# A change to a kernel

A Trainium2 kernel in Tile. Each change is traced through the code before it is run; then its result is given, and at the end why.

## The inputs

From the reference program:

~~~python
D_MODEL = 2048
BATCH = 1
SEQ = 512
DEPTH = 1
GRID_W = 64
MIX_DIM = D_MODEL
CONV_DIM = MIX_DIM // 2
NA_HEADS = 16
NA_HEAD_DIM = 64
NA_DIM = NA_HEADS * NA_HEAD_DIM
CONV_K = 31
WIN_H = 8
WIN_W = 16
IN_COLS = 2 * CONV_DIM + 3 * NA_DIM
D_FF = 5632
FFN_K = 3
EPS = 1e-6
kernel_name = "hybrid_conformer_conv_natten_convffn"
_drawn_inputs = setup_inputs
def setup_inputs(seed: int = 0) -> dict:
    key = jax.random.key(seed)
    ks = jax.random.split(key, 18)
    L = DEPTH
    def nrm(k, shape, scale):
        return jax.random.normal(k, shape, jnp.float32) * scale
    return {
        "x": nrm(ks[0], (BATCH, SEQ, D_MODEL), 1.0),
        "attn_norm_g": 1.0 + nrm(ks[1], (L, D_MODEL), 0.02),
        "w_in": nrm(ks[2], (L, D_MODEL, IN_COLS), D_MODEL ** -0.5),
        "conv_dw_w": nrm(ks[3], (L, CONV_K, CONV_DIM), CONV_K ** -0.5),
        "conv_dw_b": nrm(ks[4], (L, CONV_DIM), 0.02),
        "conv_ln_g": 1.0 + nrm(ks[5], (L, CONV_DIM), 0.02),
        "conv_ln_b": nrm(ks[6], (L, CONV_DIM), 0.02),
        "rpb": nrm(ks[7], (L, NA_HEADS, 2 * WIN_H - 1, 2 * WIN_W - 1), 0.1),
        "conv_out_g": 1.0 + nrm(ks[8], (L, CONV_DIM), 0.02),
        "na_out_g": 1.0 + nrm(ks[9], (L, NA_DIM), 0.02),
        "w_out": nrm(ks[10], (L, MIX_DIM, D_MODEL), MIX_DIM ** -0.5),
        "ffn_norm_g": 1.0 + nrm(ks[11], (L, D_MODEL), 0.02),
        "w_up": nrm(ks[12], (L, D_MODEL, 2 * D_FF), D_MODEL ** -0.5),
        "ffn_dw_w": nrm(ks[13], (L, FFN_K, 2 * D_FF), FFN_K ** -0.5),
        "ffn_dw_b": nrm(ks[14], (L, 2 * D_FF), 0.02),
        "w_down": nrm(ks[15], (L, D_FF, D_MODEL), D_FF ** -0.5),
        "final_norm_g": 1.0 + nrm(ks[16], (D_MODEL,), 0.02),
    }
def setup_inputs(seed=0):
    import zlib
    import numpy as np
    out = dict(_drawn_inputs(seed))
    spreads = {}
    factors = {'conv_dw_b': 2.711,
     'conv_ln_g': 4.234,
     'conv_ln_b': 4.912,
     'conv_out_g': 5.575,
     'na_out_g': 5.259,
     'ffn_norm_g': 5.03,
     'ffn_dw_b': 5.051,
     'final_norm_g': 2.902}
    for name, (base, spread) in spreads.items():
        noise = np.random.default_rng([zlib.crc32(name.encode()), seed]).standard_normal(out[name].shape)
        drawn = base * np.exp(spread * noise) if base else spread * noise
        out[name] = __import__('jax').numpy.asarray(drawn.astype(out[name].dtype))
    for name, factor in factors.items():
        out[name] = (out[name] * factor).astype(out[name].dtype)
    return out
~~~

## The kernel

This version passes the check below. Parts that the changes do not touch are left out, as marked.

~~~python
from contextlib import ExitStack, contextmanager, nullcontext
import numpy as np
import concourse.bass as bass
import concourse.tile as tile
from concourse import mybir
from concourse.masks import make_identity
from concourse._compat import with_exitstack
F32 = mybir.dt.float32
F32R = mybir.dt.float32r
AF = mybir.ActivationFunctionType
ALU = mybir.AluOpType
AX = mybir.AxisListType
P = 128
D = 2048
S = 512
GW = 64
CONV = 1024
HEADS = 16
DH = 64
NA = 1024
CK = 31
WH = 8
WW = 16
FF = 5632
EPS = 1e-6
KD = D // P
NC_ = CONV // P
NP_ = HEADS // 2
NF = FF // P
U = 8
PAD = CK // 2
HG = 8
NB = GW // HG
QUADS = ((1, 2), (3, 4)), ((5, 6), (7, 0))
SLOTS = 3 * DH
TURNS = (((0, 1, 5, 1, 0), (1, 1, 5, 1, 0)), ((0, 0, 0, 1, 1), (1, 0, 0, 2, 1)), ((2, 0, 1, 3, 1), (3, 0, 2, 3, 2)),
         ((4, 0, 4, 2, 3), (5, 1, 0, 2, 5)), ((4, 1, 0, 1, 5), (5, 0, 5, 1, 4)), ((6, 1, 1, 3, 5), (7, 1, 2, 2, 6)))
H = S // 2
NK = NF // 2
KEEP = 4
NT = 75
NR = 9
AHEAD = 3
FAR = 8
NW = 4
WARM = 8
ROWS = 4
SOONER = 100
TAPS = 4
NEG = -1.0e30
TURN = (3, 2, 4, 5, 1, 0, 6)
FIRST = (3, 2, 5, 0)
TURN2 = (3, 0, 4, 1, 2, 6, 5)
Q = D // 2 // S
TAIL = 4
ROW = 2048
ORDER = "aaaaVVqaqaqaqaqqqq"
NORM_AT = 5
LATER = (5, 6)
RA_AFTER = 5
PCOLS = [("g1", KD), ("dww", NC_ * CK), ("dwb", NC_), ("lng", NC_), ("lnb", NC_), ("cog", NC_),
         ("nag", NC_), ("g2", KD), ("fww", 2 * NF * 3), ("fwb", 2 * NF)]
POFF = {}
_o = 0
for _n, _w in PCOLS:
    POFF[_n] = _o
    _o += _w
NPAR = _o
@with_exitstack
def layer(ctx: ExitStack, tc: tile.TileContext, xT, xg, xn, xw, w_0, w_in, w_v, w_out, w_up, w_down, par, tab, g3, out):
    nc = tc.nc
    consts = ctx.enter_context(tc.tile_pool(name="consts", bufs=1))
    wpool = ctx.enter_context(tc.tile_pool(name="w", bufs=3))
    tp = ctx.enter_context(tc.tile_pool(name="t", bufs=NT))
    sm = ctx.enter_context(tc.tile_pool(name="sm", bufs=2))
    dram = ctx.enter_context(tc.tile_pool(name="dram", bufs=1, space=bass.MemoryType.DRAM))
    psm = ctx.enter_context(tc.tile_pool(name="psm", bufs=3, space=bass.MemoryType.PSUM))
    psa = ctx.enter_context(tc.tile_pool(name="psa", bufs=1, space=bass.MemoryType.PSUM))
    @contextmanager
    def shifted(by):
        at = tc.cur_priority
        tc.cur_priority = max(at + by, 0)
        yield
        tc.cur_priority = at + (tc.cur_priority - max(at + by, 0))
    def t2(name, dt=F32):
        return tp.tile([P, S], dt, tag="t2k", name=name)
    def t4(shape, name):
        return wpool.tile(shape, F32, tag="raw", name=name, bufs=NR)
    prm = consts.tile([P, NPAR], F32, name="prm")
    g1 = consts.tile([P, KD], F32, name="g1")
    def pc(name, i):
        o = POFF[name] + i
        return prm[:, o:o + 1]
    ones_r = consts.tile([P, P], F32R, name="ones")
# ... lines 95 to 98 left out
    ps = psm.tile([P, S], F32, tag="mm", name="warm")
    for _ in range(WARM):
        nc.tensor.matmul(ps[:, :P], ones, ones, start=True, stop=True)
    ident = consts.tile([P, P], F32, name="ident")
    make_identity(nc, ident)
    def raw_unit(src, n):
        raw = t4([P, U * P], "raw")
        return raw, nc.sync.dma_start(raw[:, :n], src)
    def parts(raw, n):
        hi = wpool.tile([P, U * P], F32R, tag="whi", name="whi", bufs=NW)
        lo = wpool.tile([P, U * P], F32R, tag="wlo", name="wlo", bufs=NW)
        with tc.issue_after(copies.pop().ins) if copies else nullcontext():
            i = nc.scalar.activation(hi[:, :n], raw[:, :n], AF.Copy)
        j = nc.vector.tensor_sub(lo[:, :n], raw[:, :n], hi[:, :n].bitcast(F32))
        with tc.issue_after(j.ins), shifted(600):
            for _ in range(min(len(taps), TAPS)):
                taps.pop(0)()
        return hi, lo, i, j
    def unit(src, n):
        return parts(raw_unit(src, n)[0], n)[:2]
    tight, taps, copies = [], [], []
    def group(ps, ws, ms, first, last):
        for k, ((hi, _, wk), (mh, ml)) in enumerate(zip(ws, ms)):
            hi = hi[:, wk * P:(wk + 1) * P]
            nc.tensor.matmul(ps, hi, mh, start=first and k == 0, stop=False)
            nc.tensor.matmul(ps, hi, ml, start=False, stop=False)
        for k, ((_, lo, wk), (mh, _)) in enumerate(zip(ws, ms)):
            i = nc.tensor.matmul(ps, lo[:, wk * P:(wk + 1) * P], mh, start=False, stop=last and k == len(ws) - 1)
        return i
    steps, asteps = [], []
    def tick(behind):
        for todo in (steps, asteps):
            while todo:
                try:
                    with tc.issue_after(behind.ins):
                        next(todo[0])
                    break
                except StopIteration:
                    todo.pop(0)
    plan, made = [], []
    def weights():
        at = weights.at
        weights.at += 1
        for i in range(at, min(at + 1 + FAR, len(plan))):
            if i in sums:
                sums.pop(i)()
        while len(made) < min(at + 1 + AHEAD, len(plan)):
            made.append(plan[len(made)]())
        return made[at]
    weights.at = 0
    sums = {}
    A11, A12, A21, A22 = range(4)
    wsum = {c: [dram.tile([P, U * P], F32, name=f"ws{c}_{k}") for k in range(NK)] for c in (1, 2, 4, 6)}
    jobs = [(c, k) for c in (1, 4, 2, 6) for k in range(NK)]
    open_job = []
    def behind(i, ins):
        tc.add_manual_dep(i.ins, ins.ins.name,
                          mybir.DependencyInfo(mybir.DependencyClass.Sync, mybir.DependencyReason.DATA),
                          reason="behind")
    def sum_ahead(ins):
        job = jobs.pop(0) if jobs else None
        if job:
            c, k = job
            a = {1: w_down[k, A22], 2: w_down[k, A21], 4: wsum[1][k], 6: wsum[4][k]}[c]
            behind(nc.gpsimd.dma_start(wsum[c][k], a), ins)
        if open_job:
            c, k = open_job.pop()
            nc.gpsimd.dma_start(wsum[c][k], w_down[k, {1: A21, 2: A11, 4: A11, 6: A12}[c]], accum_op=ALU.add,
                                max_dma_last_dim=ROW)
        if job:
            open_job.append(job)
    def split(src, g, name):
        h, l = t2(name + "h", F32R), t2(name + "l", F32R)
        nc.scalar.activation(h, src, AF.Copy, scale=g)
        nc.vector.scalar_tensor_tensor(l, src, g, h.bitcast(F32), op0=ALU.mult, op1=ALU.subtract)
        return h, l
    def sum_sq(acc, src, first, to=slice(0, S)):
        if first:
            nc.scalar.activation(acc, src, AF.Square)
        else:
            q = t2("sq")[:, to]
            nc.scalar.activation(q, src, AF.Square)
            nc.vector.tensor_add(acc, acc, q)
    def stat():
        if where:
            return psa.tile([P, S], F32, tag="tr", name="st", bufs=2)
        return psa.tile([P, 2, S], F32, tag="sc", name="st")[:, 0]
    where = []
    def root_steps(sums, n, name, bank=None, keep=None):
        v, r, y = (sm.tile([P, S // P], F32, tag="rs" + c, name="rs" + c) for c in "vry")
        h = sm.tile([P, S // P], F32R, tag="rsh", name="rsh")
        nc.vector.tensor_scalar(v, sums, 1.0 / n, EPS, op0=ALU.mult, op1=ALU.add)
        nc.scalar.activation(r, v, AF.Sqrt)
        nc.vector.tensor_mul(y, r, r)
        nc.vector.tensor_add(y, y, v)
        nc.vector.reciprocal(y, y)
        nc.vector.scalar_tensor_tensor(y, y, 2.0, r, op0=ALU.mult, op1=ALU.mult)
        nc.vector.tensor_copy(h, y)
        nc.vector.tensor_sub(v, y, h.bitcast(F32))
        if keep is not None:
            nc.vector.tensor_copy(keep, y)
        dg = [t2("dg", F32R) for _ in range(2)]
        for d, x in zip(dg, (h.bitcast(F32), v)):
            for i in range(S // P):
                nc.vector.tensor_scalar(d[:, i * P:(i + 1) * P], ident, x[:, i:i + 1], None, op0=ALU.mult)
        yield
        ps = bank() if bank else stat()
        for i in range(2):
            nc.tensor.matmul(ps, ones_r, dg[i], start=i == 0, stop=i == 1)
        res = t2(name)
        nc.scalar.activation(res, ps, AF.Copy)
        return res
    def rsqrt_steps(acc, n, name, bank=None):
        ps = stat()
        for i in range(S // P):
            nc.tensor.matmul(ps[:, i:i + 1], acc[:, i * P:(i + 1) * P], ones[:, 0:1], start=True, stop=True)
        return (yield from root_steps(ps[:, :S // P], n, name, bank))
    xs, x1 = [], []
    pin = tc.keep_in_program_order
    def split_x(k, x, g=None):
        h, l = t2("xh", F32R), t2("xl", F32R)
        g = (g1 if g is None else g)[:, k:k + 1]
        pin(nc.scalar.activation(h, x, AF.Copy, scale=g))
        pin(nc.vector.scalar_tensor_tensor(l, x, g, h.bitcast(F32), op0=ALU.mult, op1=ALU.subtract))
        xs.append((h, l))
    def piece(k0, k1):
        n = 3 * (k1 - k0) * P
        raw, i = raw_unit(w_0[:, 3 * k0 * P:3 * k1 * P], n)
        pin(i)
        w = parts(raw, n)
        for i in w[2:]:
            pin(i)
        pieces.append((k0, k1, [w[0]], w[1]))
    squares = sm.tile([P, S // P, 2], F32, tag="ss", name="ss")
    def square(t, i):
        x = t4([P, D // 2], "xn")
        pin(nc.sync.dma_start(x, xn[t * P:(t + 1) * P, i * D // 2:(i + 1) * D // 2]))
        pin(nc.scalar.activation(x, x, AF.Square, accum_out=squares[:, t, i:i + 1]))
    pieces, early = [], []
    todo = [(t, i) for t in range(S // P) for i in range(2)]
    for k in range(ROWS):
        n = 3 * P
        both = t4([P, S + n + KD], "xw")
        m = S + n + (0 if k else KD)
        pin(nc.sync.dma_start(both[:, :m], xw[k][:, :m]))
        x, raw, lo = both[:, :S], both[:, S:S + n], t2("wel", F32R)[:, :n]
        if k:
            split_x(k, x)
            his = [t2("weh", F32R)[:, :n]]
            pin(nc.scalar.activation(his[0], raw, AF.Copy))
        else:
            his = [t2("weh", F32R)[:, :P], t2("weh", F32R)[:, P:n]]
            h, l = t2("xh", F32R), t2("xl", F32R)
            g = both[:, S + n:S + n + 1]
            pin(nc.scalar.activation(h[:, :H], x[:, :H], AF.Copy, scale=g))
            pin(nc.vector.tensor_copy(his[0], raw[:, :P]))
            pin(nc.vector.tensor_scalar(h[:, H:], x[:, H:], g, None, op0=ALU.mult))
            pin(nc.scalar.activation(his[1], raw[:, P:], AF.Copy))
            pin(nc.vector.tensor_copy(g1, both[:, S + n:]))
            pin(nc.vector.scalar_tensor_tensor(l, x, g, h.bitcast(F32), op0=ALU.mult, op1=ALU.subtract))
            xs.append((h, l))
        o = 0
        for h in his:
            to = slice(o, o + h.shape[-1])
            pin(nc.vector.tensor_sub(lo[:, to], raw[:, to], h.bitcast(F32)))
            o = to.stop
        pieces.append((k, k + 1, his, lo))
    for p in range(ROWS // 2, KD // 2):
        x = t4([P, 2 * S], "x")
        pin(nc.sync.dma_start(x, xg[p]))
        for k in range(2):
            split_x(2 * p + k, x[:, k * S:(k + 1) * S])
        piece(2 * p, 2 * p + 2)
        if p > 2:
            square(*todo.pop(0))
    for u in range(2):
        raw, i = raw_unit(w_in[1, :, u * U * P:(u + 1) * U * P], U * P)
        pin(i)
        early.append(raw)
        while len(todo) > 2 * (1 - u):
            square(*todo.pop(0))
    last = pin(nc.sync.dma_start(prm, par))
    for i in range(6):
        plan.append(lambda i=i: parts(early[i - 4], U * P)[:2] if i > 3 else None)
    a_, q_, v_ = iter(range(NC_)), iter(range(NP_)), iter(range(2))
    for step in ORDER:
        if step == "V":
            half = next(v_)
            for u in range(KD // 2):
                plan.append(lambda half=half, u=u: unit(w_v[half, u], U * P))
            continue
        i = next(a_ if step == "a" else q_)
        for n in ((NC_ + i, i) if step == "a" else (2 * NC_ + j * NP_ + i for j in range(2))):
            for u in range(KD // U):
                plan.append(lambda n=n, u=u: unit(w_in[n, :, u * U * P:(u + 1) * U * P], U * P))
    del plan[6:14]
    for half in range(2):
        for d in range(KD):
            plan.append(lambda half=half, d=d: unit(w_out[half, d], U * P))
    rstd, late = [], []
    rstd_t = consts.tile([P, S // P], F32, name="rstdt")
    def stats1():
        for _ in range(2):
            yield
        sums = sm.tile([P, S // P], F32, tag="s1", name="s1")
        nc.vector.tensor_reduce(sums, squares, axis=AX.X, op=ALU.add)
        rstd.append((yield from root_steps(sums, D, "rstd1", keep=rstd_t)))
    steps.append(stats1())
    def project(n):
        ps = psm.tile([P, S], F32, tag="mm", name="pj")
        for u in range(KD // U):
            w = weights()
            m = group(ps, [(*w, k) for k in range(U)], xs[u * U:(u + 1) * U], u == 0, u == KD // U - 1)
            behind_unit(m)
        return ps
    def behind_unit(m):
        tick(m)
        if weights.at > 6 and weights.at % 2:
            sum_ahead(m)
        while late:
            late.pop()()
    vs = []
    def project_v(half):
        if half:
            banks = [psm.tile([P, S], F32, tag="mm", name="pv") for _ in range(3)]
            banks.append(psa.tile([P, S], F32, tag="po", name="pv"))
        else:
            two = psa.tile([P, 2, S], F32, tag="sc", name="pv")
            banks = [psa.tile([P, S], F32, tag="tr", name="pv", bufs=2) for _ in range(2)] + [two[:, 0], two[:, 1]]
        for u in range(KD // 2):
            w = weights()
            last = u == KD // 2 - 1
            todo = [(x, l, k, c) for x, l in ((0, 0), (1, 0), (0, 1)) for k in range(2) for c in range(S // P)]
            if last:
                todo.sort(key=lambda a: a[3])
            for x, l, k, c in todo:
                m = nc.tensor.matmul(banks[c], xs[2 * u + k][x][:, c * P:(c + 1) * P], w[l][:, k * S:(k + 1) * S],
                                     start=u == x == l == k == 0, stop=last and l == k == 1)
            behind_unit(m)
        vs.append([])
        for c, ps in enumerate(banks):
            vs[-1].append(t2("v"))
            if c % 2:
                nc.vector.tensor_scalar(vs[-1][c], ps, rstd_t[:, c:c + 1], None, op0=ALU.mult)
            else:
                nc.scalar.activation(vs[-1][c], ps, AF.Copy, scale=rstd_t[:, c:c + 1])
    def grid(t):
        return t.rearrange("p (r g c) -> p g r c", g=NB, r=WH)
    def blocks(t):
        return t.rearrange("p (g r c) -> p g r c", g=NB, r=WH)
    ys, ypair, gate = [], [], []
    def glu(i):
        pg = gate.pop() if gate else project(NC_ + i)
        pv = project(i)
        late.append(lambda: gated(i, pg, pv))
    def first_glu():
        three = [psa.tile([P, S], F32, tag="tr", name="pj", bufs=2) for _ in range(2)]
        three.append(psm.tile([P, S], F32, tag="mm", name="pj"))
        for n, (k0, k1, his, lo) in enumerate(pieces):
            hi = [h[:, o:o + P] for h in his for o in range(0, h.shape[-1], P)]
            if n > 5:
                weights()
            for k in range(k0, k1):
                for x in range(2):
                    for i, ps in enumerate(three):
                        nc.tensor.matmul(ps, hi[3 * (k - k0) + i], xs[k][x], start=k == x == 0, stop=False)
            for k in range(k0, k1):
                for i, ps in enumerate(three):
                    o = (3 * (k - k0) + i) * P
                    m = nc.tensor.matmul(ps, lo[:, o:o + P], xs[k][0], start=False, stop=k == KD - 1)
            if n > 5:
                tick(m)
        gate.append(three[2])
        gated(0, *three[:2])
    def gated(i, pg, pv):
        g = t2("gate")
        nc.vector.tensor_mul(g, pg, rstd[0])
        nc.scalar.activation(g, g, AF.Sigmoid)
        nc.vector.tensor_mul(g, g, rstd[0])
        h = t2("ch")
        nc.vector.tensor_mul(grid(h), blocks(pv), blocks(g))
        if i % 2 == 0:
            ypair.append(t4([P, 2, S], "y"))
        y = ypair[-1][:, i % 2]
        def tap(j):
            o = POFF["dww"] + i * CK + j
            a, b = max(PAD - j, 0), S + min(PAD - j, 0)
            if j == PAD:
                nc.vector.tensor_scalar(y, h, prm[:, o:o + 1], pc("dwb", i), op0=ALU.mult, op1=ALU.add)
            else:
                nc.vector.scalar_tensor_tensor(y[:, a:b], h[:, a + j - PAD:b + j - PAD], prm[:, o:o + 1], y[:, a:b],
                                               op0=ALU.mult, op1=ALU.add)
        taps.extend(lambda j=j: tap(j) for j in [PAD] + [j for j in range(CK) if j != PAD])
        ys.append(y)
    ma, ra = [], []
    def group_a():
        yield
        while taps:
            yield
        acc = t2("acc")
        nc.vector.tensor_add(acc, ys[0], ys[1])
        for i in range(2, NC_):
            nc.vector.tensor_add(acc, acc, ys[i])
        yield
        ps = psa.tile([P, 2, S], F32, tag="sc", name="st")[:, 0]
        nc.tensor.matmul(ps, ones, acc, start=True, stop=True)
        mu = t2("mu")
        nc.vector.tensor_scalar(mu, ps, 1.0 / CONV, None, op0=ALU.mult)
        acc = t2("acc")
        for i in range(NC_):
            nc.vector.tensor_sub(ys[i], ys[i], mu)
            sum_sq(acc, ys[i], i == 0)
        yield
        yield
        r = yield from rsqrt_steps(acc, CONV, "rln")
        acc = t2("acc")
        for i in range(NC_):
            nc.vector.tensor_mul(ys[i], ys[i], r)
            nc.scalar.activation(ys[i], ys[i], AF.Silu, scale=pc("lng", i), bias=pc("lnb", i))
            ma.append(split(ys[i], pc("cog", i), "ma"))
        for i in range(NC_):
            sum_sq(acc, ys[i], i == 0)
        for _ in range(RA_AFTER):
            yield
        ra.append((yield from rsqrt_steps(acc, CONV, "ra",
                                          lambda: psa.tile([P, S], F32, tag="po", name="st"))))
    mb, rb = [], []
    acc_na = t2("accna")
    def qk(p):
        got = []
        for j, nm in enumerate("qk"):
            ps = project(2 * NC_ + j * NP_ + p)
            got.append(t2(nm))
            nc.vector.tensor_mul(got[-1], ps, rstd[0])
        return got
    def attend(p, q, k):
        hps = [slice(j * DH, (j + 1) * DH) for j in range(2)]
        v, soft = vs[2 * p // NP_], []
        cols = [slice(p % (NP_ // 2) * P + j * DH, p % (NP_ // 2) * P + (j + 1) * DH) for j in range(2)]
        def scores(quad, both, more=False):
            todo = [[], []]
            for i, (odd, even) in enumerate(quad):
                if even:
                    todo[i] += [(odd, 0, odd - 1, 3), (even, 3, even - 1, 3)]
                else:
                    todo[i] += [(odd, 0, odd - 1, 2), (odd, 2, 0, 2), (even, 4, even, 2)]
            order = [(1, 0), (1, 1), (0, 0), (0, 1)] if len(todo[1]) > 2 else [(0, 0), (1, 0), (0, 1), (1, 1)]
            order += [(1, 2)] * (len(todo[1]) > 2)
            for i, n in order:
                b, to, g, w = todo[i][n]
                for j, hp in enumerate(hps):
                    m = nc.tensor.matmul(both[j][hps[i], to * DH:(to + w) * DH], q[hp, b * DH:(b + 1) * DH],
                                         k[hp, g * DH:(g + w) * DH], start=True, stop=True)
                    if more or (i, n, j) != (*order[0], 0):
                        pin(m)
        def softmax(both, tb):
            for j in range(2):
                flat = t2("s")[:, :2 * SLOTS]
                s = flat.rearrange("p (i k) -> p i k", i=2)
                nc.vector.scalar_tensor_tensor(flat, both[j], DH ** -0.5, tb[:, j], op0=ALU.mult, op1=ALU.add)
                nm = sm.tile([P, 2], F32, tag="nm", name="nm")
                nc.vector.tensor_reduce(nm, s, axis=AX.X, op=ALU.max, negate=True)
                su = sm.tile([P, 2], F32, tag="su", name="su")
                for i in range(2):
                    nc.scalar.activation(s[:, i], s[:, i], AF.Exp, bias=nm[:, i:i + 1], accum_out=su[:, i:i + 1])
                nc.vector.reciprocal(su, su)
                for i in range(2):
                    nc.scalar.activation(s[:, i], s[:, i], AF.Copy, scale=su[:, i:i + 1])
                soft.append(flat)
        pts = []
        def turn(two, more):
            for j in range(2):
                s, ps = soft.pop(0), two[j].rearrange("p (h c k) -> p c h k", h=2, c=3)
                for c in range(3):
                    m = nc.tensor.transpose(ps[:, c], s[:, c * P:(c + 1) * P], ident)
                    if more or c or j:
                        pin(m)
        def turned_p(two):
            for ps in two:
                pt = t2("pt")[:, :2 * SLOTS]
                with shifted(-SOONER):
                    i = nc.scalar.activation(pt, ps, AF.Copy)
                pts.append(pt)
            copies[:] = [i]
        def values(po):
            for n, slot in enumerate(TURNS):
                for i, (g, quad, at, w, b) in enumerate(slot):
                    for j in (1, 0):
                        m = nc.tensor.matmul(po[i][hps[j], b * DH:(b + w) * DH], v[g // 2][hps[i], cols[j]],
                                             pts[2 * quad + j][hps[i], at * DH:(at + w) * DH],
                                             start=n == 0, stop=n == len(TURNS) - 1, skip_group_check=True)
                        if (n, i, j) != (0, 0, 1):
                            pin(m)
        tabs = [t4([P, 2, 2 * SLOTS], "tab") for _ in QUADS]
        for n, tb in enumerate(tabs):
            i = nc.sync.dma_start(tb, tab[2 * p:2 * p + 2, :, n * 2 * SLOTS:(n + 1) * 2 * SLOTS]
                                  .rearrange("h p k -> p h k"))
            if p == 0:
                pin(i)
        yield
        def banks(name):
            two = psa.tile([P, 2, S], F32, tag="sc", name=name)
            return [two[:, j, :2 * SLOTS] for j in range(2)] + [
                psa.tile([P, 2 * SLOTS], F32, tag="tr", name=name, bufs=2) for _ in range(2)]
        four = banks("sc")
        scores(QUADS[0], four[:2])
        scores(QUADS[1], four[2:], True)
        softmax(four[:2], tabs[0])
        softmax(four[2:], tabs[1])
        for _ in range(4 if p in LATER else 3):
            yield
        four = banks("trp")
        turn(four[:2], False)
        turn(four[2:], True)
        turned_p(four)
        yield
        two = psa.tile([P, 2, S], F32, tag="sc", name="po")
        po = [two[:, i] for i in range(2)]
        values(po)
        ao = t2("ao")
        nc.scalar.activation(grid(ao), blocks(po[0]), AF.Copy)
        nc.vector.tensor_add(grid(ao), grid(ao), blocks(po[1]))
        mb.append(split(ao, pc("nag", p), "mb"))
        sum_sq(acc_na, ao, p == 0)
        yield
    p, n = -1, 0
    for step in ORDER:
        if step == "a":
            if n < 2:
                with tc.issue_after(last.ins):
                    glu(n) if n else first_glu()
            else:
                glu(n)
            n += 1
            continue
        if step == "V":
            project_v(len(vs))
            continue
        p += 1
        steps.append(attend(p, *qk(p)))
        if p == NORM_AT:
            asteps.append(group_a())
    x2 = []
    for d in range(KD):
        xk = t2("x2")
        nc.sync.dma_start(xk, xT[d // 2][:, d % 2 * S:(d % 2 + 1) * S])
        x2.append(xk)
    def out_half(m, read):
        for d in range(KD):
            w = weights()
            ps = psm.tile([P, S], F32, tag="mm", name="po2")
            i = group(ps, [(*w, k) for k in range(U)], m, True, True)
            tick(i)
            if d % 3 == 0:
                sum_ahead(i)
            read(d, ps)
    wait = []
    def norm_b():
        rb.append((yield from rsqrt_steps(acc_na, NA, "rna")))
    def read_a(d, ps):
        wait.append((d, ps))
        while ra and wait:
            d, ps = wait.pop(0)
            t = t2("oa")
            nc.vector.tensor_mul(t, ps, ra[0])
            nc.vector.tensor_add(x2[d], x2[d], t)
    steps.append(norm_b())
    assert len(ma) == NC_
    out_half(ma, read_a)
    assert not steps and not asteps and not wait
    acc2 = t2("acc2")
    xt = dram.tile([S // P, P, D], F32, name="xt")
    comb = [[] for _ in range(7)]
    def halves(src, c):
        t = t2("xc", F32R)
        nc.scalar.activation(t[:, :H], src, AF.Copy)
        nc.vector.tensor_sub(t[:, H:], src, t[:, :H].bitcast(F32))
        comb[c].append(t)
    def turned(d):
        ps = psa.tile([P, S // P, P], F32, tag="tr", name="trx", bufs=2)
        for t in range(S // P):
            nc.tensor.transpose(ps[:, t, :], x2[d][:, t * P:(t + 1) * P], ident)
        r = t2("xt").rearrange("p (t k) -> p t k", t=S // P)
        nc.scalar.activation(r, ps, AF.Copy, scale=1.0 if d < KD // 2 else -1.0)
        nc.scalar.dma_start(xt[:, :, d * P:(d + 1) * P].rearrange("t p k -> p t k"), r)
    def after(d, ps):
# ... lines 585 to 587 left out
        t = t2("b")
        nc.scalar.activation(t, x2[d], AF.Copy, scale=pc("g2", d))
        bs[d % 2] = t[:, :H], t[:, H:]
        if d % 2 == 0:
# ... lines 592 to 606 left out
        for i in (d - 1, d):
            sum_sq(acc2, x2[i], i == 0)
        for i in (d - 2, d - 1):
            if i >= 0:
                turned(i)
    bs = [None, None]
    rstd2 = []
    fwn = consts.tile([P, 3 * NF], F32, name="fwn")
    nc.vector.tensor_scalar(fwn, prm[:, POFF["fww"] + 3 * NF:POFF["fww"] + 6 * NF], -1.0, None, op0=ALU.mult)
    def stats2():
        rstd2.append((yield from rsqrt_steps(acc2, D, "rstd2")))
        turned(KD - 1)
    def factors(f, at):
        def load(q):
            a["q", q] = raw_unit(w_up[f, q], U * P)[0]
            return a["q", q]
        def summed(c, q1, q2):
            a[c] = raw_unit(w_up[f, q1], U * P)[0]
            nc.gpsimd.dma_start(a[c], w_up[f, q2], accum_op=ALU.add)
        def make(c):
            if c in plain and ("q", plain[c]) not in a:
                load(plain[c])
            if c in plain:
                return a["q", plain[c]]
            if c == 1:
                return a[1]
            if c == 4:
                add(a[2], a[2], load(A22))
            elif c == 6:
                add(a[2], a[2], a["q", A12])
            return a[2]
        a = {}
        plain = {0: A22, 3: A11, 5: A12}
        sums[at + TURN.index(2)] = lambda: summed(2, A21, A11)
        sums[at + TURN.index(1)] = lambda: summed(1, A22, A21)
        return [lambda c=c: parts(make(c), U * P)[:2] for c in TURN]
    add = nc.vector.tensor_add
    for f in range(NF):
        plan.extend(factors(f, len(plan)))
    order2 = [*range(NK - KEEP // 2, NK), *range(NK - KEEP // 2)]
    def unit2(c, k):
        return unit(wsum[c][k] if c in wsum else w_down[k, {0: A22, 3: A11, 5: A12}[c]], U * P)
    for c in TURN2:
        for k in order2:
            plan.append(lambda c=c, k=k: (unit2(c, k), pre.pop(0) if pre else operand(c, k)))
    out_half(mb, after)
    where.append(1)
    steps.append(stats2())
    pa = psa.tile([P, 2, S], F32, tag="sc", name="pu")[:, 0]
    pe = psa.tile([P, S], F32, tag="po", name="pu")
    pd_, pb, pc_ = (psm.tile([P, S], F32, tag="mm", name="pu") for _ in range(3))
    for x in (pe, pd_, pb):
        nc.tensor.matmul(x, comb[3][0][:, :P], comb[3][0], start=True, stop=True)
    def up(f, done):
        def product(c, ps, more):
            hi, lo = wt = weights()
            turns = [(part, n, k) for part, n in ((lo, H), (hi, S))[::-1 if c in FIRST else 1]
                     for k in range(U)]
            if f == 0 and c == 3:
                turns.sort(key=lambda a: a[2])
            for j, (part, n, k) in enumerate(turns):
                i = nc.tensor.matmul(ps[:, :n], part[:, k * P:(k + 1) * P], comb[c][k][:, :n],
                                     start=j == 0 and not more, stop=j == 2 * U - 1, skip_group_check=more)
                if j == 0 and tight:
                    pin(i)
            tick(i)
            done(TURN.index(c), i)
        def copied(to, ps):
            with shifted(-100):
                nc.scalar.activation(to, ps, AF.Copy)
        def folded(to, ps):
            nc.scalar.activation(to, ps[..., H:], AF.Copy)
            add(to, to, ps[..., :H])
        product(3, pa, False)
        tight[:] = [1] * (f > 0)
        copied(pd_, pa)
        product(2, pc_, False)
        w = t2("w")[:, :H]
        folded(w, pc_)
        product(4, pa, True)
        copied(pe, pa)
        product(5, pd_, True)
# ... lines 689 to 694 left out
        by = v.rearrange("p (i t) -> p i t", i=2)
# ... lines 696 to 701 left out
    def conv3(a, n):
        y = t2("uy")
        o = POFF["fww"] + 3 * n
        w, o = (prm, o) if n < NF else (fwn, o - POFF["fww"] - 3 * NF)
        nc.scalar.activation(y, a, AF.Identity, scale=w[:, o + 1:o + 2], bias=pc("fwb", n))
        nc.vector.scalar_tensor_tensor(y[:, 1:], a[:, :S - 1], w[:, o:o + 1], y[:, 1:], op0=ALU.mult, op1=ALU.add)
        nc.vector.scalar_tensor_tensor(y[:, :S - 1], a[:, 1:], w[:, o + 2:o + 3], y[:, :S - 1],
                                       op0=ALU.mult, op1=ALU.add)
        return y
    hs = [None] * NF
    hd = [dram.tile([P, S], F32, name=f"h{f}") for f in range(NF - KEEP)]
# ... lines 713 to 753 left out
    pre = []
    def again(at, i):
        if at in (1, 3):
            pre.extend(operand(TURN2[0], k) for k in order2[len(pre):KEEP // 2 + (at > 1)])
        for _ in range(6):
            if back:
                f = back.pop(0)
                hs[f] = t2("h")
                behind(nc.gpsimd.dma_start(hs[f], hd[f]), i)
    def paced(at, i):
        if at == 3:
            sum_ahead(i)
# ... lines 766 to 769 left out
    def four(first):
        if first:
            b = psa.tile([P, 2, S], F32, tag="sc", name="pd2")
            return [b[:, 0], b[:, 1]] + [psa.tile([P, S], F32, tag="tr", name="pd", bufs=2) for _ in range(2)]
        return [psm.tile([P, S], F32, tag="mm", name="pd") for _ in range(3)] + [psa.tile([P, S], F32, tag="po",
                                                                                         name="pd")]
    def product2(c, ps, more):
        def feed(got, banks, start, stop):
            for kind in range(3):
                for i in banks:
                    t, d = divmod(i, Q)
                    d = slice(d * S, (d + 1) * S)
                    for j, ((wh, wl), h) in enumerate(got):
                        o = H if kind == 1 else 0
                        w = wl if kind == 2 else wh
                        m = nc.tensor.matmul(ps[i], h[:, o + t * P:o + (t + 1) * P], w[:, d],
                                             start=start and not more and kind == 0 and j == 0,
                                             stop=stop and kind == 2 and j == len(got) - 1, skip_group_check=more)
            return m
# ... lines 789 to 797 left out
    def rest(th, dh):
        r = []
        for i in range(2 * Q):
            t, d = divmod(i, Q)
            x = t2("xr")
            o = (Q * dh + d) * S
            nc.sync.dma_start(x, xt[2 * th + t][:, o:o + S])
            r.append(x)
        return r
    gs = []
    def factors3():
        for d in range(2 * Q):
            gs.append(t2("g3"))
            nc.sync.dma_start(gs[d], g3[:, d * S:(d + 1) * S])
            yield
        for g in gs[Q:]:
            nc.vector.tensor_scalar(g, g, -1.0, None, op0=ALU.mult)
            yield
    sq = [sm.tile([P, 2, 2 * Q], F32, tag="sq", name="sq") for _ in range(2)]
    def taken(x, ps):
        for a, b in zip(x, ps):
            add(a, a, b)
            yield
    def ready(x, ps, th, dh, only=range(2 * Q), whole=False, fused=()):
        for i in only:
            t, d = divmod(i, Q)
# ... lines 824 to 834 left out
    def prime(x):
        primed.extend(four(True))
        for a, b in zip(x, primed):
            nc.scalar.activation(b, a, AF.Copy)
            yield
    def all_but_one(th, t):
        m = sm.tile([P, 1], F32, tag="nm", name="rsm")
        nc.vector.tensor_reduce(m, sq[th][:, t, :2 * Q - 1], axis=AX.X, op=ALU.add)
        nc.vector.tensor_scalar(m, m, 1.0 / D, EPS, op0=ALU.mult, op1=ALU.add)
        return m
    def write(th, t, ys, most=None, fused=()):
        most = most or all_but_one(th, t)
        v, r, y = (sm.tile([P, 1], F32, tag="rs" + c, name="rs" + c) for c in "vry")
# ... lines 848 to 853 left out
        for d in range(Q):
            for dh in range(2):
# ... lines 856 to 865 left out
                yield
    def run(c, ps, more):
        for _ in product2(c, ps, more):
            pass
    def then(*g):
        for x in g:
            yield from x
# ... lines 873 to 901 left out
def _cols(a):
    return np.asarray(a).reshape(-1, P).T
def _units(w):
    k, n = w.shape
    return w.reshape(k // P, P, n // P, P).transpose(2, 1, 0, 3).reshape(n // P, P, k)
def kernel(**inputs):
# ... lines 908 to 911 left out
    by = np.arange(S).reshape(WH, NB, HG).transpose(1, 0, 2).reshape(-1)
# ... lines 913 to 937 left out
    tab = np.full((HEADS, P, 2, 6, DH), NEG, rpb.dtype)
    for n, quad in enumerate(QUADS):
# ... lines 940 to 948 left out
    tab = tab.reshape(HEADS, P, -1)
# ... lines 950 to 954 left out
    args = [nc.dram_tensor(f"in_{n}", v.shape, mybir.dt.from_np(v.dtype), kind="ExternalInput").ap()
            for n, v in arrays.items()]
    out = nc.dram_tensor("out_T", (S, D), F32, kind="ExternalOutput").ap()
# ... lines 958 to 962 left out
~~~

## The check

Each version is built for the chip and then run in the instruction-level simulator with its race detector on. The run must end, and the outputs must be finite and agree with the reference within bounds. A version can fail by a data race, a semaphore race, a deadlock, NaN or inf, wrong values, a read of memory that it has not written, or a refusal by the build. The simulator fills memory that was never written with NaN and refuses most reads of bytes that still belong to an earlier tile. Tile gives a tile its slot at its first write; tiles of one tag take their slots in the order in which the code first writes them, while other ready work may be reordered; a deadlock over slots is found when the kernel is built.

## Change 1, to the kernel above

~~~diff
--- before.py
+++ after.py
@@ -54,8 +54,7 @@
 Q = D // 2 // S
 TAIL = 4
 ROW = 2048
-ORDER = "aaaaVVqaqaqaqaqqqq"
-NORM_AT = 5
+ORDER = "aaaaaVVqaqaqaqqqqq"
 LATER = (5, 6)
 RA_AFTER = 5
 PCOLS = [("g1", KD), ("dww", NC_ * CK), ("dwb", NC_), ("lng", NC_), ("lnb", NC_), ("cog", NC_),
@@ -131,7 +130,9 @@
             while todo:
                 try:
                     with tc.issue_after(behind.ins):
-                        next(todo[0])
+                        alone = next(todo[0])
+                    if alone:
+                        return
                     break
                 except StopIteration:
                     todo.pop(0)
@@ -182,9 +183,9 @@
     def stat():
         if where:
             return psa.tile([P, S], F32, tag="tr", name="st", bufs=2)
-        return psa.tile([P, 2, S], F32, tag="sc", name="st")[:, 0]
+        return psa.tile([P, S], F32, tag="po", name="st")
     where = []
-    def root_steps(sums, n, name, bank=None, keep=None):
+    def root_steps(sums, n, name, keep=None):
         v, r, y = (sm.tile([P, S // P], F32, tag="rs" + c, name="rs" + c) for c in "vry")
         h = sm.tile([P, S // P], F32R, tag="rsh", name="rsh")
         nc.vector.tensor_scalar(v, sums, 1.0 / n, EPS, op0=ALU.mult, op1=ALU.add)
@@ -202,17 +203,17 @@
             for i in range(S // P):
                 nc.vector.tensor_scalar(d[:, i * P:(i + 1) * P], ident, x[:, i:i + 1], None, op0=ALU.mult)
         yield
-        ps = bank() if bank else stat()
+        ps = stat()
         for i in range(2):
             nc.tensor.matmul(ps, ones_r, dg[i], start=i == 0, stop=i == 1)
         res = t2(name)
         nc.scalar.activation(res, ps, AF.Copy)
         return res
-    def rsqrt_steps(acc, n, name, bank=None):
+    def rsqrt_steps(acc, n, name):
         ps = stat()
         for i in range(S // P):
             nc.tensor.matmul(ps[:, i:i + 1], acc[:, i * P:(i + 1) * P], ones[:, 0:1], start=True, stop=True)
-        return (yield from root_steps(ps[:, :S // P], n, name, bank))
+        return (yield from root_steps(ps[:, :S // P], n, name))
     xs, x1 = [], []
     pin = tc.keep_in_program_order
     def split_x(k, x, g=None):
@@ -312,11 +313,11 @@
             behind_unit(m)
         return ps
     def behind_unit(m):
+        while late:
+            late.pop()()
         tick(m)
         if weights.at > 6 and weights.at % 2:
             sum_ahead(m)
-        while late:
-            late.pop()()
     vs = []
     def project_v(half):
         if half:
@@ -348,9 +349,11 @@
         return t.rearrange("p (g r c) -> p g r c", g=NB, r=WH)
     ys, ypair, gate = [], [], []
     def glu(i):
+        g = []
         pg = gate.pop() if gate else project(NC_ + i)
+        late.append(lambda: g.append(gates(pg)))
         pv = project(i)
-        late.append(lambda: gated(i, pg, pv))
+        late.append(lambda: gated(i, g.pop(), pv))
     def first_glu():
         three = [psa.tile([P, S], F32, tag="tr", name="pj", bufs=2) for _ in range(2)]
         three.append(psm.tile([P, S], F32, tag="mm", name="pj"))
@@ -369,12 +372,14 @@
             if n > 5:
                 tick(m)
         gate.append(three[2])
-        gated(0, *three[:2])
-    def gated(i, pg, pv):
+        gated(0, gates(three[0]), three[1])
+    def gates(pg):
         g = t2("gate")
         nc.vector.tensor_mul(g, pg, rstd[0])
         nc.scalar.activation(g, g, AF.Sigmoid)
         nc.vector.tensor_mul(g, g, rstd[0])
+        return g
+    def gated(i, g, pv):
         h = t2("ch")
         nc.vector.tensor_mul(grid(h), blocks(pv), blocks(g))
         if i % 2 == 0:
@@ -400,7 +405,7 @@
         for i in range(2, NC_):
             nc.vector.tensor_add(acc, acc, ys[i])
         yield
-        ps = psa.tile([P, 2, S], F32, tag="sc", name="st")[:, 0]
+        ps = stat()
         nc.tensor.matmul(ps, ones, acc, start=True, stop=True)
         mu = t2("mu")
         nc.vector.tensor_scalar(mu, ps, 1.0 / CONV, None, op0=ALU.mult)
@@ -420,8 +425,7 @@
             sum_sq(acc, ys[i], i == 0)
         for _ in range(RA_AFTER):
             yield
-        ra.append((yield from rsqrt_steps(acc, CONV, "ra",
-                                          lambda: psa.tile([P, S], F32, tag="po", name="st"))))
+        ra.append((yield from rsqrt_steps(acc, CONV, "ra")))
     mb, rb = [], []
     acc_na = t2("accna")
     def qk(p):
@@ -431,11 +435,14 @@
             got.append(t2(nm))
             nc.vector.tensor_mul(got[-1], ps, rstd[0])
         return got
-    def attend(p, q, k):
-        hps = [slice(j * DH, (j + 1) * DH) for j in range(2)]
-        v, soft = vs[2 * p // NP_], []
-        cols = [slice(p % (NP_ // 2) * P + j * DH, p % (NP_ // 2) * P + (j + 1) * DH) for j in range(2)]
-        def scores(quad, both, more=False):
+    hps = [slice(j * DH, (j + 1) * DH) for j in range(2)]
+    qks = []
+    def attention():
+        def banks(name):
+            two = psa.tile([P, 2, S], F32, tag="sc", name=name)
+            return [two[:, j, :2 * SLOTS] for j in range(2)] + [
+                psa.tile([P, 2 * SLOTS], F32, tag="tr", name=name, bufs=2) for _ in range(2)]
+        def scores(q, k, quad, both, more):
             todo = [[], []]
             for i, (odd, even) in enumerate(quad):
                 if even:
@@ -452,6 +459,7 @@
                     if more or (i, n, j) != (*order[0], 0):
                         pin(m)
         def softmax(both, tb):
+            soft = []
             for j in range(2):
                 flat = t2("s")[:, :2 * SLOTS]
                 s = flat.rearrange("p (i k) -> p i k", i=2)
@@ -465,22 +473,26 @@
                 for i in range(2):
                     nc.scalar.activation(s[:, i], s[:, i], AF.Copy, scale=su[:, i:i + 1])
                 soft.append(flat)
-        pts = []
-        def turn(two, more):
-            for j in range(2):
-                s, ps = soft.pop(0), two[j].rearrange("p (h c k) -> p c h k", h=2, c=3)
+            return soft
+        def turn(soft, four):
+            for n, (s, ps) in enumerate(zip(soft, four)):
+                ps = ps.rearrange("p (h c k) -> p c h k", h=2, c=3)
                 for c in range(3):
                     m = nc.tensor.transpose(ps[:, c], s[:, c * P:(c + 1) * P], ident)
-                    if more or c or j:
+                    if n or c:
                         pin(m)
-        def turned_p(two):
-            for ps in two:
+        def turned_p(four):
+            pts = []
+            for ps in four:
                 pt = t2("pt")[:, :2 * SLOTS]
                 with shifted(-SOONER):
                     i = nc.scalar.activation(pt, ps, AF.Copy)
                 pts.append(pt)
             copies[:] = [i]
-        def values(po):
+            return pts
+        def values(p, pts, po):
+            v = vs[2 * p // NP_]
+            cols = [slice(at, at + DH) for at in (p % (NP_ // 2) * P + j * DH for j in range(2))]
             for n, slot in enumerate(TURNS):
                 for i, (g, quad, at, w, b) in enumerate(slot):
                     for j in (1, 0):
@@ -489,38 +501,39 @@
                                              start=n == 0, stop=n == len(TURNS) - 1, skip_group_check=True)
                         if (n, i, j) != (0, 0, 1):
                             pin(m)
-        tabs = [t4([P, 2, 2 * SLOTS], "tab") for _ in QUADS]
-        for n, tb in enumerate(tabs):
-            i = nc.sync.dma_start(tb, tab[2 * p:2 * p + 2, :, n * 2 * SLOTS:(n + 1) * 2 * SLOTS]
-                                  .rearrange("h p k -> p h k"))
-            if p == 0:
-                pin(i)
-        yield
-        def banks(name):
-            two = psa.tile([P, 2, S], F32, tag="sc", name=name)
-            return [two[:, j, :2 * SLOTS] for j in range(2)] + [
-                psa.tile([P, 2 * SLOTS], F32, tag="tr", name=name, bufs=2) for _ in range(2)]
-        four = banks("sc")
-        scores(QUADS[0], four[:2])
-        scores(QUADS[1], four[2:], True)
-        softmax(four[:2], tabs[0])
-        softmax(four[2:], tabs[1])
-        for _ in range(4 if p in LATER else 3):
-            yield
-        four = banks("trp")
-        turn(four[:2], False)
-        turn(four[2:], True)
-        turned_p(four)
-        yield
-        two = psa.tile([P, 2, S], F32, tag="sc", name="po")
-        po = [two[:, i] for i in range(2)]
-        values(po)
-        ao = t2("ao")
-        nc.scalar.activation(grid(ao), blocks(po[0]), AF.Copy)
-        nc.vector.tensor_add(grid(ao), grid(ao), blocks(po[1]))
-        mb.append(split(ao, pc("nag", p), "mb"))
-        sum_sq(acc_na, ao, p == 0)
-        yield
+        def taken(p, po):
+            ao = t2("ao")
+            nc.scalar.activation(grid(ao), blocks(po[0]), AF.Copy)
+            nc.vector.tensor_add(grid(ao), grid(ao), blocks(po[1]))
+            mb.append(split(ao, pc("nag", p), "mb"))
+            sum_sq(acc_na, ao, p == 0)
+        pts = None
+        for p in range(NP_ + 1):
+            while len(qks) < min(p + 1, NP_):
+                yield
+            if p < NP_:
+                tabs = [t4([P, 2, 2 * SLOTS], "tab") for _ in QUADS]
+                for n, tb in enumerate(tabs):
+                    nc.sync.dma_start(tb, tab[2 * p:2 * p + 2, :, n * 2 * SLOTS:(n + 1) * 2 * SLOTS]
+                                      .rearrange("h p k -> p h k"))
+            yield
+            if p:
+                po = [psa.tile([P, S], F32, tag="po", name="po"), psm.tile([P, S], F32, tag="mm", name="po")]
+                values(p - 1, pts, po)
+            if p < NP_:
+                four = banks("sc")
+                for n, quad in enumerate(QUADS):
+                    scores(*qks[p], quad, four[2 * n:][:2], p or n)
+            if p:
+                taken(p - 1, po)
+            if p == NP_:
+                return
+            soft = [s for n in range(2) for s in softmax(four[2 * n:][:2], tabs[n])]
+            for i in range(4 if p in LATER else 3):
+                yield i == 0
+            four = banks("trp")
+            turn(soft, four)
+            pts = turned_p(four)
     p, n = -1, 0
     for step in ORDER:
         if step == "a":
@@ -530,14 +543,16 @@
             else:
                 glu(n)
             n += 1
+            if n == NC_:
+                asteps.append(group_a())
             continue
         if step == "V":
             project_v(len(vs))
             continue
         p += 1
-        steps.append(attend(p, *qk(p)))
-        if p == NORM_AT:
-            asteps.append(group_a())
+        qks.append(qk(p))
+        if p == 0:
+            steps.append(attention())
     x2 = []
     for d in range(KD):
         xk = t2("x2")
~~~

### Trace

1. Hunks in order.
 - `ORDER` becomes `aaaaaVVqaqaqaqqqqq`; `NORM_AT` goes.
 - `tick` returns early on a true yield.
 - `stat()` moves from tag `sc` to tag `po`; the `bank` arguments go.
 - `behind_unit` runs `late` before `tick`.
 - `gated` is split into `gates` and `gated`.
 - `group_a` uses `stat()` throughout.
 - Eight `attend` generators become one `attention`, whose `values` writes one `po` bank and one `mm` bank.
 - `group_a` is queued after the eighth `a`; the tab loads of p=0 lose their pin.

2. Order string. It holds 5+3=8 `a`, 2 `V` and 3+5=8 `q`. Plan entries are built from the same string, and `del plan[6:14]` removes the units of the first two `a`, which still lead. Entries 4 and 5 serve `project(1)`, so weights and use stay aligned.

3. Can `late` run out of order, or find `g` empty? On entry to `glu(2)`, `late` holds `gated(1)`, and the first unit of the gate product pops it. `gates(pg)` is then appended, and the first unit of `project(i)` pops that, filling `g`. Only afterwards is `gated` appended. `glu(1)` skips the gate product, but `gated(0)` ran directly, so `late` was empty. Each pop finds one entry.

4. `rstd[0]` before `gates(three[0])`: `first_glu` ticks at pieces 6 to 9. `stats1` yields twice, does its sums at the third tick, and returns at the fourth. `rstd` and `rstd_t` are written before the first reader.

5. Tick times, counted from the end of q0. Ticks 1-4 are a5, 5-8 q1, 9-12 a6, 13-16 q2, 17-20 a7, 21-24 q3, 25-28 q4, 29-32 q5, 33-36 q6, 37-40 q7, 41-56 `out_half(ma)`.
 Attention loads tabs at 1 and scores p0 at 2. It turns at 5, then waits for q1 and loads tabs at 9. Values 0 with scores 1 come at 10, values 1 at 18, values 2 at 26, values 3 at 30, values 4 at 34. Since p=5 and p=6 are in `LATER`, values 5 come at 39, values 6 at 44, values 7 at 48. `norm_b` starts at 48 and ends at 49, so `assert not steps` holds.

6. Taps decide when `group_a` proceeds. `parts` drains four per unit. After `gated(0)` there are 31; a1 leaves 23, a2 38, a3 53, a4 68. V0 starts with `gated(4)` and ends at 67, V1 at 35, q0 at 19, tick 4 at 3. Tick 5 empties the list and adds 31; ticks 13 and 21 repeat that. `ys` reaches eight at tick 21, before the tick body, because `late` now runs first. The list is empty at tick 29.

7. `group_a` skips 26, 30, 34, 39 and 44, the ticks whose yield is true. Its sum is at 29, the mean at 31, a bare yield at 32, the first `rsqrt_steps` at 33, its finish and all eight `ma` at 35. The five `RA_AFTER` yields fall on 35, 36, 37, 38 and 40. The last statistic starts at 41 and `ra` is appended at 42. `len(ma) == NC_` holds after tick 40.

8. Does `read_a` hold too many `mm` banks? Products d=0 (tick 41) and d=1 (tick 42) wait; the read after tick 42 finds `ra` and drains both. That is two of three banks, and no `values` tile falls on 41 or 42. A delay to tick 45 would have left d=0..3 needing four banks, but step 6 gives 42.

9. `mm` with the new `values` tile. At tick 10 the gate product of a6 is finished, so the order is pg, po, pv. Three slots serve; the next q and k products find two free: pg's, read by `gates` at tick 11, and po's, read by `taken` at 10. At tick 39 the k product is half accumulated: q is already read, k and po are live. At 44 and 48 the live pair is one output product and po. The accumulating k and po sit in different banks, so one's `start` does not touch the other's bits; the Trainium skill puts that clearing at one 2 KiB bank by the written quadrants.

10. Tag `po`, one slot. V1 uses it while no statistic or attention is open. `values` and `taken` finish with it inside one tick, and the true yield keeps `group_a` out of that tick. At 48 `norm_b` follows in the same tick, after `taken` has read it. In `rsqrt_steps` the first bank is read by `tensor_scalar` before the second `stat()` is first written. No cycle arises.

11. Tags `sc` and `tr`: scores of p are written after `values(p-1)`, whose `pts` copies already emptied the transposed banks. Transposes come after both softmaxes read the scores. The first score is pinned after values of earlier work, neither waiting on anything later. Banks total 3+2+2+1=8, unchanged.

12. Tag `t2k`, 75 slots. At tick 40: `xs` 32, `ma` 16, `mb` 12, second `vs` half 4 (the first half ended with values 3 at tick 30), `rstd`, `acc_na` and `acc` 3, q7 and k7 2, softmax 4: 73. At tick 38, 67 plus four softmax tiles is 71; all transposes precede the first `pt` copy, so the `pt` tiles replace the softmax tiles. At tick 35 the total is 70 plus a temporary square. `x2` comes after `xs` is done. The margin is thin but positive.

13. Tag `raw`, nine slots: four `y`, two tabs, three streaming. Tabs are requested only once their q and k exist and are read one tick later. Older raws wait on `whi` slots whose matmuls are already issued, so nothing waits on later work. The unpinned tabs of p=0 still have their data ordered by Tile.

14. Indices: `soft` keeps quad-major order, matching `pts[2 * quad + j]`; `vs[2 * p // NP_]` and `cols` receive `p - 1`. `taken` multiplies by `nag` of the same p, and `sum_sq` starts at p=0. Operands are PSUM with one SBUF partner at most, legal for VectorE and ScalarE. The lines of `after` are left out, so any use there is not judged.

15. Weighing. No race, stale read or index fault followed from the steps. The riskiest new access is the `mm` bank taken by `values` next to waiting output products; `while ra and wait` at tick 42 closes it, two ticks before the next `values`. Slot pressure in `t2k` (73 of 75) is the other narrow place. The forecast is a pass.

Verdict before the run: it passes the check (chance of passing: 82 in 100).

### Result

The version passed the check. It also gave the right result on a Trainium2 chip.

## Why change 1 passed

A near version deadlocked:

~~~text
DeadlockException: Deadlock detected!
Tile po2_4335 (needed by I-4336, InstMatmult from kernel.py::123) is waiting for a slot of tag 'mm' of pool 'psm' (bufs=3); all of that tag's slots are held by po2_4213, po2_4246, po2_4277.
Tile whi_4461 (needed by I-4463, InstActivation from kernel.py::111) is waiting for a slot of tag 'whi' (without tag= or offset=, a tile's tag is its name) of pool 'w' (bufs=4); all of that tag's slots are held by whi_4209, whi_4242, whi_4273, whi_4331.
[cut]
~~~

From that version to this one:

~~~diff
--- before.py
+++ after.py
@@ -55,6 +55,5 @@
 TAIL = 4
 ROW = 2048
-ORDER = "aaaaaVVqaaqaqqqqqq"
-NORM_AT = 5
+ORDER = "aaaaaVVqaqaqaqqqqq"
 LATER = (5, 6)
 RA_AFTER = 5
@@ -545,4 +544,6 @@
                 glu(n)
             n += 1
+            if n == NC_:
+                asteps.append(group_a())
             continue
         if step == "V":
@@ -553,6 +554,4 @@
         if p == 0:
             steps.append(attention())
-        if p == NORM_AT:
-            asteps.append(group_a())
     x2 = []
     for d in range(KD):
~~~

The riskiest place is tag `mm`, three slots. In `out_half(ma)` each product keeps its bank in `wait` until `ra` is filled, and `tick(i)` runs behind the product, so `ra` must come by the tick of d=2.

Counted from the end of q0, the taps run out at tick 29 in both versions. Here `if n == NC_:` queues `group_a` after tick 20: sum at 29, mean at 31, `ma` at 35, `ra` at 42. That is d=1, so two banks wait.

The near version queued it at `if p == NORM_AT:`, after tick 32. It first runs at 33, sums at 35, makes `ma` at 40 and fills `ra` at 47, the tick of d=6. `issue_after` puts that work behind d=6, while d=3 already needs a fourth bank. The message agrees: `po2_4335` waits for `mm`, all held by `po2_4213`, `po2_4246`, `po2_4277`. The `whi` wait is likely a consequence, as weights back up behind the stalled product.

The rule, from the code and the message: at most three unread products before `ra`. The queueing place decides; by this count the `ORDER` edit alone leaves `ra` at 47 (not run).

The trace in hindsight. No step that the verdict rests on is false. Step 7 has one slip: it lists tick 44 among those `group_a` skips, though by its own count `group_a` had ended at 42. Step 8 also credits 42 to step 6, where it is step 7 that gives it. Step 8 decided the case, fed by the tick counts of steps 5 to 7: taps empty at 29, `ma` at 35, the five `RA_AFTER` yields on 35, 36, 37, 38 and 40, `ra` at 42. All recount the same. Its remark that a delay to tick 45 "would have left d=0..3 needing four banks" is the fault the near version met, there with `ra` at 47. Step 12's 73 of 75 and 71 at tick 38 also recount. The result settles that slot totals in `t2k`, `raw`, `po` and `mm` suffice. Step 14 left `after` unjudged because its lines are left out; the verdict did not rest on it.

To carry over. When a change moves where a paced generator is queued, count its ticks, including those it is made to skip, up to the value that releases held PSUM banks, and compare with how many products can wait in that tag's slots.
